# A change to a kernel

A Trainium2 kernel in Tile. Each change is traced through the code before it is run; then its result is given, and at the end why.

## The inputs

From the reference program:

~~~python
D_MODEL = 1024
BATCH = 1
SEQ = 1024
DEPTH = 1
GRID_W = 64
CTX_LEN = 256
HG_DK = 128
HG_WIDTH = D_MODEL // 2
HG_HEADS = HG_WIDTH // HG_DK
HG_CHUNK = 64
SC_WIDTH = D_MODEL // 4
SC_TAPS = 3
SG_WIDTH = D_MODEL // 4
SG_HEADS = 4
SG_HEAD_DIM = SG_WIDTH // SG_HEADS
SG_CHUNK = 128
MIX_WIDTH = HG_WIDTH + SC_WIDTH + SG_WIDTH
HG_STATE_COLS = 3 * HG_WIDTH
IN_COLS = 5 * HG_WIDTH + 3 * SC_WIDTH + 2 * SG_WIDTH
D_FF = 2816
N_MOD = 6
ALPHA = (2 * DEPTH) ** 0.25
BETA = (8 * DEPTH) ** -0.25
EPS = 1e-6
TINY = 1e-30
O_Q = 3 * HG_WIDTH
O_G = 4 * HG_WIDTH
O_SC = 5 * HG_WIDTH
O_SG = O_SC + 3 * SC_WIDTH
kernel_name = 'hybrid_hgrn2_shortconv_chunkmlp_dit'
F32 = jnp.float32
_first_inputs = setup_inputs
_narrow_inputs = setup_inputs
~~~

The reference program's inputs, by name, type and shape:

~~~text
x: float32 [1, 1024, 1024]
c: float32 [1, 1024]
ctx: float32 [1, 256, 1024]
c_ctx: float32 [1024]
ada_w: float32 [1, 1024, 6144]
ada_b: float32 [1, 6144]
w_in: float32 [1, 1024, 3840]
hg_lb: float32 [1, 2, 512]
hg_norm_g: float32 [1, 128]
sc_conv_w: float32 [1, 3, 256]
sg_ln_g: float32 [1, 256]
sg_ln_b: float32 [1, 256]
sg_w: float32 [1, 4, 128, 128]
sg_b: float32 [1, 4, 128]
w_out: float32 [1, 1024, 1024]
ln1_g: float32 [1, 1024]
ln1_b: float32 [1, 1024]
ffn_up: float32 [1, 1024, 5632]
ffn_conv_w: float32 [1, 3, 3, 2816]
ffn_conv_b: float32 [1, 2816]
ffn_down: float32 [1, 2816, 1024]
ln2_g: float32 [1, 1024]
ln2_b: float32 [1, 1024]
~~~

## The kernel

This version passes the check below. Parts that the changes do not touch are left out, as marked.

~~~python
from contextlib import ExitStack
import concourse.bass as bass
import concourse.tile as tile
from concourse import mybir
from concourse.masks import make_identity
F32 = mybir.dt.float32
F32R = mybir.dt.float32r
I32 = mybir.dt.int32
U8 = mybir.dt.uint8
AF = mybir.ActivationFunctionType
ALU = mybir.AluOpType
PSUM = bass.MemoryType.PSUM
DRAM = bass.MemoryType.DRAM
P = 128
T = 1024
D = 1024
TC = 256
KT = 8
NT = 8
DFF = 2816
FT = 22
H = 4
ALPHA = 2.0 ** 0.25
# ... lines 24 to 26 left out
ROWS, COLS = 16, 64
C_ADAB = 0
C_LB = 48
C_NG = 56
C_SCW = 57
C_CW = 63
C_CB = 63 + 9 * FT
C_N = C_CB + FT
# ... lines 35 to 40 stand in the diff
    def name(self, s):
        self.n += 1
        return f"{s}{self.n}"
    def S(self, shape=(1024,), dt=F32, nm="s"):
        return self.sp.tile([P, *shape], dt, tag="S", name=self.name(nm))
    def Wt(self, shape=(1024,), dt=F32R, nm="w"):
        return self.wp.tile([P, *shape], dt, tag="W", bufs=6, name=self.name(nm))
    def Rt(self, shape=(512,), nm="r"):
        return self.wp.tile([P, *shape], F32, tag="R", bufs=self.NR, name=self.name(nm))
    def bank(self, tag="A", shape=(512,)):
        return self.pp.tile([P, *shape], F32, tag=tag, bufs=4, name=self.name("ps" + tag))
    def small(self, shape, dt=F32, nm="sm", bufs=4):
        return self.cp.tile([P, *shape], dt, tag=nm, bufs=bufs, name=self.name(nm))
    def split(self, src, hi, lo):
        nc = self.nc
        nc.scalar.copy(hi, src)
        nc.vector.tensor_tensor(out=lo, in0=src, in1=hi.bitcast(F32), op=ALU.subtract)
    def load_unit(self, src, shape):
        hi, lo = self.Wt(shape, nm="wh"), self.Wt(shape, nm="wl")
        n = shape[0] // 2
        for i in range(2):
            c = slice(i * n, (i + 1) * n)
# ... lines 63 to 69 stand in the diff
    def mm3(self, out, lh, ll, rh, rl, first, last):
        mm = self.nc.tensor.matmul
        mm(out, lh, rh, start=first, stop=False)
        mm(out, lh, rl, start=False, stop=False)
        mm(out, ll, rh, start=False, stop=last)
    def rsqrt(self, y, v, n):
        nc = self.nc
        t = self.small([n], nm="nwt")
        yi = y.bitcast(I32)
        nc.vector.tensor_scalar(out=yi, in0=v.bitcast(I32), scalar1=1, scalar2=None, op0=ALU.logical_shift_right)
        nc.vector.tensor_scalar(out=yi, in0=yi, scalar1=-1, scalar2=0x5F3759DF, op0=ALU.mult, op1=ALU.add)
        for _ in range(3):
            nc.vector.tensor_tensor(out=t, in0=v, in1=y, op=ALU.mult)
            nc.vector.scalar_tensor_tensor(out=t, in0=t, scalar=-0.5, in1=y, op0=ALU.mult, op1=ALU.mult)
            nc.vector.scalar_tensor_tensor(out=y, in0=t, scalar=1.5, in1=y, op0=ALU.add, op1=ALU.mult)
    def ln_stats(self, tiles, tag):
        nc = self.nc
        n = len(tiles)
        mv = self.small([n, 2], nm=f"mv{tag}", bufs=2)
        for j, x in enumerate(tiles):
            st = self.small([2, 6], nm="bnst")
            for c in range(2):
                nc.vector.bn_stats(out=st[:, c, :], in_=x[:, c * 512:(c + 1) * 512])
            nc.vector.bn_aggr(out=mv[:, j, :], in_=st)
        ve = self.small([n], nm=f"ve{tag}", bufs=2)
        rs = self.small([n], nm=f"rs{tag}", bufs=2)
# ... lines 96 to 98 left out
    def normalise(self, dst, x, mv, rs, j):
        self.nc.vector.tensor_scalar(out=dst, in0=x, scalar1=mv[:, j, 0:1], scalar2=rs[:, j:j + 1],
                                     op0=ALU.subtract, op1=ALU.mult)
    def ada_col(self, j, sc, dst, tiles):
        nc = self.nc
        acc = self.small([2], nm="adaacc")
        n = D // len(tiles)
        for i, t in enumerate(tiles):
            nc.vector.tensor_tensor_reduce(out=t, in0=t, in1=sc[:, i * n:(i + 1) * n], scale=1.0,
                                           scalar=0.0 if i == 0 else acc[:, 0:1],
                                           op0=ALU.mult, op1=ALU.add, accum_out=acc[:, i:i + 1])
        acc = acc[:, len(tiles) - 1:len(tiles)]
        if (j // 8) in (1, 4):
            nc.vector.tensor_scalar(out=dst, in0=acc, scalar1=self.par[:, C_ADAB + j:C_ADAB + j + 1],
                                    scalar2=1.0, op0=ALU.add, op1=ALU.add)
        else:
            nc.vector.tensor_tensor(out=dst, in0=acc, in1=self.par[:, C_ADAB + j:C_ADAB + j + 1], op=ALU.add)
    def ada_load(self, j):
        ts = []
        for i in range(2):
            t = self.Rt()
            self.nc.sync.dma_start(t, self.a["ada"][j][:, i * 512:(i + 1) * 512])
            ts.append(t)
        return ts
    def build(self):
        tc, nc, a = self.tc, self.nc, self.a
        self.NR = 4
        with ExitStack() as ctx:
            self.cp = ctx.enter_context(tc.tile_pool(name="const", bufs=1))
            self.wp = ctx.enter_context(tc.tile_pool(name="wts", bufs=1))
            self.pp = ctx.enter_context(tc.tile_pool(name="psum", bufs=4, space=PSUM))
            self.dp = ctx.enter_context(tc.tile_pool(name="dram", bufs=1, space=DRAM))
            self.xnew = [self.dp.tile([P, D], F32, name=f"xnew{t}") for t in range(NT)]
            right = dict(side="right", reuse_waits="tile")
# ... lines 133 to 174 stand in the diff
        make_identity(nc, self.ident)
        self.ones = cp.tile([P, P], F32, name="ones")
        nc.gpsimd.memset(self.ones, 1.0)
        self.par = cp.tile([P, C_N], F32, name="par")
        nc.sync.dma_start(self.par, a["par"])
        self.mods = cp.tile([P, 48], F32, name="mods")
        self.cmods = cp.tile([P, 16], F32, name="cmods")
        self.s0 = cp.tile([P, H, 2, P], F32, name="s0")
        self.masks = cp.tile([P, 7, P], U8, name="masks")
        tmp = pool.tile([P, 4, P], I32, name="masktmp")
        ii, x, y = tmp[:, 0, :], tmp[:, 1, :], tmp[:, 2, :]
# ... lines 186 to 192 left out
        lb = self.par[:, C_LB:C_LB + 8]
        e = self.small([8], nm="lbe", bufs=1)
        r = self.small([8], nm="lbr", bufs=1)
        mx = self.small([8], nm="lbm", bufs=1)
        nc.vector.tensor_copy(mx, lb)
        nc.vector.tensor_tensor(out=e, in0=lb, in1=mx, op=ALU.subtract)
        nc.scalar.activation(e, e, AF.Exp)
        nc.vector.reciprocal(r, e)
        nc.vector.tensor_tensor(out=e, in0=e, in1=r, op=ALU.mult)
        self.lb = cp.tile([P, 8], F32, name="lb")
# ... lines 203 to 257 stand in the diff
            s = slice(g * 512, (g + 1) * 512)
            for kt in range(KT):
                self.mm3(banks[g], hi[:, kt, :], lo[:, kt, :], self.xh[kt][:, s], self.xl[kt][:, s], kt == 0, kt == KT - 1)
    def unit(self, ct):
        return self.load_unit(self.a["win"][ct], (KT, P))
    def proj(self, ct, tag="A"):
        u = self.unit(ct)
        b = [self.bank(tag) for _ in range(2)]
        self.proj_fm(u, b)
        return b
    def unit_tm(self, src):
        return [self.load_unit(src[i], (4, 256)) for i in range(2)]
    def proj_tm(self, src, xh, xl, ntt, evac):
        u = self.unit_tm(src)
        for t in range(ntt):
            if t % 2 == 0:
                b = self.bank("A", (2, 256))
            for kt in range(KT):
                hi, lo = u[kt // 4]
                lh, ll = xh(kt, t), xl(kt, t)
                self.mm3(b[:, t % 2, :], lh, ll, hi[:, kt % 4, :], lo[:, kt % 4, :],
                         kt == 0 and t % 2 == 0, kt == KT - 1 and t % 2 == 1)
            if t % 2 == 1:
                evac(t // 2, b)
# ... lines 282 to 319 stand in the diff
        self.proj_tm(self.a["wi"][i], xh, xl, NT,
                     lambda t2, b: self.nc.scalar.copy(vt[:, 2 * t2:2 * t2 + 2, :], b))
        return vt
    def scan_prep(self, s, h, zf, zb, zq):
        nc = self.nc
# ... lines 325 to 347 stand in the diff
        kq, F, Q, KD = s["kq"], s["F"], s["Q"], s["KD"]
        PT = s["PT"].rearrange("p (c t) -> p c t", t=P)
        for g in range(2):
            b = self.bank("B", (4, P))
            for c in range(4):
                t = slice((g * 4 + c) * P, (g * 4 + c + 1) * P)
                nc.tensor.matmul(b[:, c, :], KD[:, t], Q[:, t], start=c == 0, stop=c == 3)
            nc.scalar.copy(PT[:, g * 4:g * 4 + 4, :], b)
        for l in range(7):
            B = 1 << l
            n = T // (2 * B)
            A = self.S(nm="A")
            nc.scalar.copy(A.rearrange("p (n h b) -> p n h b", h=2, b=B),
                           strided(kq, 0, [[2 * B, n], [T + B, 2], [1, B]]))
            for g in range(2):
                b = self.bank("B", (4, P))
                for c in range(4):
                    t0 = (g * 4 + c) * P
                    nc.tensor.matmul(b[:, c, :], A[:, t0:t0 + P],
                                     strided(kq, 3 * T + t0, [[2 * B, P // (2 * B)], [B - T, 2], [1, B]]),
                                     start=c == 0, stop=c == 3)
                m = self.masks[:, l, :].rearrange("p (o t) -> p o t", o=1).broadcast_to([P, 4, P])
                nc.vector.copy_predicated(PT[:, g * 4:g * 4 + 4, :], m, b)
            fwd = strided(kq, 0, [[2 * T + B, 2], [2 * B, n], [1, B]])
            nc.vector.tensor_tensor(out=fwd, in0=fwd, in1=strided(F[0], B, [[-B, 2], [2 * B, n], [0, B]]), op=ALU.mult)
            bwd = strided(kq, T + B, [[2 * T - B, 2], [2 * B, n], [1, B]])
# ... lines 374 to 377 left out
    def scan_states(self, s, h, vt):
        nc = self.nc
        kq, F, PT = s["kq"], s["F"], s["PT"].rearrange("p (c t) -> p c t", t=P)
        hv = slice((h % 2) * P, (h % 2 + 1) * P)
        st = []
        for d in range(2):
# ... lines 384 to 397 left out
            order = range(NT) if d == 0 else range(NT - 1, -1, -1)
# ... lines 399 to 407 left out
        O = self.S((NT, P), nm="O")
        OSQ = self.S((NT, P), nm="OSQ")
        for g in range(2):
# ... lines 411 to 418 left out
            nc.scalar.activation(OSQ[:, g * 4:g * 4 + 4, :], O[:, g * 4:g * 4 + 4, :], AF.Square)
        b = self.bank("B", (8,))
        for c in range(NT):
            nc.tensor.matmul(b[:, c:c + 1], OSQ[:, c, :], self.ones[:, 0:1], start=c == 0, stop=c == NT - 1)
        ms, r = self.small([8], nm="rms", bufs=2), self.small([8], nm="rmr", bufs=2)
        nc.vector.tensor_scalar(out=ms, in0=b, scalar1=1.0 / P, scalar2=EPS, op0=ALU.mult, op1=ALU.add)
        self.rsqrt(r, ms, 8)
        b = self.pp.tile([8, P], F32, tag="B", bufs=4, name=self.name("rT"))
        nc.tensor.transpose(b, r, self.ident)
        rT = self.small([P], nm="diag", bufs=1)[0:8]
        nc.vector.tensor_copy(rT, b)
        for g in range(2):
            b = self.bank("B", (4, P))
            for c in range(4):
                k = g * 4 + c
                nc.tensor.matmul(b[:, c, :], self.ident[0:8, k:k + 1].broadcast_to([8, P]), rT, start=c == 0, stop=c == 3)
            o = O[:, g * 4:g * 4 + 4, :]
            nc.vector.tensor_tensor(out=o, in0=o, in1=b, op=ALU.mult)
        return O.rearrange("p c t -> p (c t)")
    def gate_head(self, O, h):
        nc = self.nc
        z = self.proj(16 + h)
        G = self.S(nm="G")
        for g in range(2):
            c = slice(g * 512, (g + 1) * 512)
# ... lines 444 to 453 stand in the diff
        xt = []
        for t in range(2):
            x = self.S(nm="ctx")
            nc.sync.dma_start(x, a["ctx"][t * P:(t + 1) * P])
            xt.append(x)
# ... lines 459 to 477 stand in the diff
                         lambda kt, t: cl[kt // 4][:, kt % 4, t * P:(t + 1) * P], 2,
                         lambda t2, b, i=i: nc.scalar.copy(vc[:, :, i * 256:(i + 1) * 256], b))
        for h in range(H):
            fk = self.S((2, 2, TC), nm="cfk")
            b = self.bank("A", (2, TC))
            for d in range(2):
                hi, lo = self.unit((1 + d) * 4 + h)
                for kt in range(KT):
                    self.mm3(b[:, d, :], hi[:, kt, :], lo[:, kt, :], ch[kt // 4][:, kt % 4, :], cl[kt // 4][:, kt % 4, :],
                             kt == 0 and d == 0, kt == KT - 1 and d == 1)
            nc.scalar.activation(fk[:, 0], b, AF.Sigmoid)
            nc.scalar.activation(fk[:, 1], b, AF.Sigmoid, scale=-1.0)
            dk = self.S((2, 512), nm="dk")
            dec = dk[:, 0, :].rearrange("p (d t) -> p d t", t=TC)
            for d in range(2):
                lb, oml = self.lb[:, d * 4 + h:d * 4 + h + 1], self.oml[:, d * 4 + h:d * 4 + h + 1]
# ... lines 494 to 500 stand in the diff
                    o = strided(dk, n - 1, [[-1, n]])
                    i0 = strided(fk, n, [[-1, n]])
                else:
                    nc.vector.memset(dec[:, 1, 0:1], 1.0)
                    o = strided(dk, TC + 1, [[1, n]])
                    i0 = strided(fk, TC, [[1, n]])
                nc.vector.tensor_tensor_scan(o, i0, i0, 1.0, ALU.mult, ALU.bypass)
                nc.vector.tensor_tensor(out=k, in0=k, in1=dec[:, d, :], op=ALU.mult)
            tp = self.bank("B", (4, P))
            for d in range(2):
                for j in range(2):
                    nc.tensor.transpose(tp[:, d * 2 + j, :], fk[:, 1, d, j * P:(j + 1) * P], self.ident)
            kt_ = dk[:, 1, :].rearrange("p (j k) -> p j k", k=P)
            nc.scalar.copy(kt_, tp)
            sp = self.bank("B", (2, P))
# ... lines 516 to 519 left out
            nc.scalar.copy(self.s0[:, h], sp)
    def short_conv(self):
        nc = self.nc
        res = []
        for f in range(2):
            y, cc, o = self.S(nm="scy"), self.S(nm="scc"), self.S(nm="sco")
            zc, zh = self.proj(22 + f), self.proj(24 + f)
            for g in range(2):
                s = slice(g * 512, (g + 1) * 512)
                nc.scalar.copy(cc[:, s], zc[g])
                nc.vector.tensor_tensor(out=y[:, s], in0=cc[:, s], in1=zh[g], op=ALU.mult)
            w = [self.par[:, C_SCW + f * 3 + i:C_SCW + f * 3 + i + 1] for i in range(3)]
            nc.scalar.activation(o, y, AF.Identity, scale=w[1])
            nc.vector.scalar_tensor_tensor(out=o[:, 1:T], in0=y[:, 0:T - 1], scalar=w[0], in1=o[:, 1:T], op0=ALU.mult, op1=ALU.add)
            nc.vector.scalar_tensor_tensor(out=o[:, 0:T - 1], in0=y[:, 1:T], scalar=w[2], in1=o[:, 0:T - 1], op0=ALU.mult, op1=ALU.add)
            zb = self.proj(20 + f)
            for g in range(2):
                s = slice(g * 512, (g + 1) * 512)
                nc.vector.tensor_tensor(out=o[:, s], in0=o[:, s], in1=zb[g], op=ALU.mult)
            res.append(o)
        return res
    def spatial_gate(self):
        nc, a = self.nc, self.a
        rows = self.S((2, 512), nm="sgrow")
# ... lines 544 to 551 left out
        xh, xl = self.x_tm()
        self.proj_tm(a["wv"], xh, xl, NT, lambda t2, b: nc.scalar.copy(VS[t2 // 2][:, (t2 % 2) * 2:(t2 % 2) * 2 + 2, :], b))
        sq = self.S((4, 256), nm="sgsq")
        for i in range(2):
            v = VS[i].rearrange("p t (h c) -> p (t h) c", c=64)
            q = sq.rearrange("p t (h c) -> p (t h) c", c=64)
            m, ve, rs = (self.small([16], nm=f"sg{x}", bufs=1) for x in "mvr")
            nc.vector.tensor_reduce(out=m, in_=v, axis=mybir.AxisListType.X, op=ALU.add)
            nc.vector.tensor_scalar(out=m, in0=m, scalar1=1.0 / 64, scalar2=None, op0=ALU.mult)
            bc = lambda x: x.rearrange("p (n o) -> p n o", o=1).broadcast_to([P, 16, 64])
            nc.vector.tensor_tensor(out=v, in0=v, in1=bc(m), op=ALU.subtract)
            nc.scalar.activation(q, v, AF.Square)
            nc.vector.tensor_reduce(out=ve, in_=q, axis=mybir.AxisListType.X, op=ALU.add)
            nc.vector.tensor_scalar(out=ve, in0=ve, scalar1=1.0 / 64, scalar2=EPS, op0=ALU.mult, op1=ALU.add)
            self.rsqrt(rs, ve, 16)
            nc.vector.tensor_tensor(out=v, in0=v, in1=bc(rs), op=ALU.mult)
            for j, op in ((0, ALU.mult), (1, ALU.add)):
                r = rows[:, j:j + 1, 0:256].broadcast_to([P, 4, 256])
                nc.vector.tensor_tensor(out=VS[i], in0=VS[i], in1=r, op=op)
        res = []
        for p in range(2):
            zu = self.proj(26 + p)
            o = self.S((NT, P), nm="sgo")
            for g in range(2):
                b = self.bank("B", (4, P))
                for c in range(4):
                    for hh in range(2):
                        hd = p * 2 + hh
                        nc.tensor.matmul(b[hh * 64:(hh + 1) * 64, c, :], VS[g][:, c, hd * 64:(hd + 1) * 64], wsb[:, hd, :],
                                         start=c == 0, stop=c == 3)
                og = o[:, g * 4:g * 4 + 4, :]
                nc.vector.tensor_tensor(out=og, in0=b, in1=wsb[:, 4 + p:5 + p, :].broadcast_to([P, 4, P]), op=ALU.add)
# ... lines 584 to 592 stand in the diff
                k = g * 4 + j
                dg = self.small([P], nm="diag", bufs=1)
                nc.vector.tensor_scalar(out=dg, in0=self.ident, scalar1=self.mods[:, m * 8 + k:m * 8 + k + 1], scalar2=None, op0=ALU.mult)
                nc.tensor.matmul(b[:, j, :], self.ones, dg, start=j == 0, stop=j == 3)
            nc.scalar.copy(row[:, g * 512:(g + 1) * 512], b.rearrange("p c t -> p (c t)"))
        return row
    def row(self, name):
# ... lines 600 to 629 stand in the diff
                self.split(self.mix[kt][:, t * P:(t + 1) * P], mh[:, kt, :], ml[:, kt, :])
            banks = [self.bank("A") for _ in range(2)]
            for c in range(2):
# ... lines 633 to 648 stand in the diff
            for j in range(4):
                kt = q * 4 + j
                nc.tensor.transpose(tp[:, j, :], xn[:, kt * P:(kt + 1) * P], self.ident)
            for j in range(4):
                kt = q * 4 + j
                nc.scalar.activation(xn[:, kt * P:(kt + 1) * P], tp[:, j, :], AF.Identity,
                                     scale=self.mods[:, 32 + kt:33 + kt], bias=self.mods[:, 24 + kt:25 + kt])
            for j2 in range(2):
                k2 = q * 2 + j2
                v = xn[:, k2 * 256:(k2 + 1) * 256].rearrange("p (k t) -> p k t", t=P)
                self.split(v, self.x2[k2][0][g][:, :, c], self.x2[k2][1][g][:, :, c])
    def ffn_up(self, up):
        nc, a = self.nc, self.a
        for f in range(FT):
            h = self.h[f]
            asb = up.tile([P, T], F32, tag="a", bufs=2, name=self.name("a"))
            za = self.proj2(a["wup"][f], "A")
            cw = lambda i, j: self.par[:, C_CW + f * 9 + i * 3 + j:C_CW + f * 9 + i * 3 + j + 1]
            for g in range(2):
                s = slice(g * 512, (g + 1) * 512)
                nc.scalar.activation(h[:, s], za[g], AF.Identity, scale=cw(1, 1), bias=self.par[:, C_CB + f:C_CB + f + 1])
                nc.scalar.copy(asb[:, s], za[g])
            a3, h3 = (x.rearrange("p (r c) -> p r c", c=COLS) for x in (asb, h))
            for i in range(3):
                for j in range(3):
# ... lines 674 to 679 left out
                    nc.vector.scalar_tensor_tensor(out=o, in0=a3[:, r0 + di:r1 + di, c0 + dj:c1 + dj], scalar=cw(i, j), in1=o,
                                                   op0=ALU.mult, op1=ALU.add)
            nc.scalar.activation(h, h, AF.Gelu)
            zg = self.proj2(a["wup"][FT + f], "B")
            for g in range(2):
                s = slice(g * 512, (g + 1) * 512)
                nc.vector.tensor_tensor(out=h[:, s], in0=h[:, s], in1=zg[g], op=ALU.mult)
    def proj2(self, src, tag):
        hi, lo = self.load_unit(src, (KT, P))
        banks = [self.bank(tag) for _ in range(2)]
        for g in range(2):
            for kt in range(KT):
                xh, xl = (self.x2[kt // 2][p][g][:, kt % 2, :] for p in range(2))
                self.mm3(banks[g], hi[:, kt, :], lo[:, kt, :], xh, xl, kt == 0, kt == KT - 1)
# ... lines 694 to 701 stand in the diff
            def work(t, f, hh, wh, wl):
                s = slice(t * P, (t + 1) * P)
                for c in range(2):
# ... lines 705 to 712 stand in the diff
                hh = dn.tile([P, 2, 512], F32R, tag="dh", bufs=4, name=self.name("dh"))
                self.split(self.h[f][:, g * 512:(g + 1) * 512], hh[:, 0, :], hh[:, 1, :])
                if f < FT - LAST:
                    for t in range(4):
# ... lines 717 to 731 stand in the diff
    c = np.ascontiguousarray
    w = x["w_in"][0]
    fm = w.reshape(KT, P, 30, P).transpose(2, 1, 0, 3)
    tm = lambda m: c(m.reshape(2, 4, P, -1, 256).transpose(3, 0, 2, 1, 4))
    up = x["ffn_up"][0].reshape(KT, P, 2 * FT, P).transpose(2, 1, 0, 3)
    w0 = np.stack([w[:, o:o + P].reshape(KT, P, P) for o in (512, 1024, 1536)], axis=2).reshape(KT, P, 384)
    col = lambda v: v.reshape(-1, P).T
    cw = x["ffn_conv_w"][0].reshape(9, FT, P).transpose(2, 1, 0).reshape(P, 9 * FT)
# ... lines 740 to 742 left out
    r = dict(
        x=x["x"][0], c=x["c"].reshape(1, D), ctx=x["ctx"][0], c_ctx=x["c_ctx"].reshape(1, D),
        ada=x["ada_w"][0].T.reshape(48, P, D), par=par, win=fm, w0=w0, wi=tm(w[:, 0:512]), wv=tm(w[:, 3584:3840])[0],
        sg_w=x["sg_w"][0].transpose(2, 0, 1), sg_b=x["sg_b"][0], sg_ln_g=x["sg_ln_g"].reshape(1, 256),
        sg_ln_b=x["sg_ln_b"].reshape(1, 256), w_out=x["w_out"][0], wup=up, w_down=x["ffn_down"][0],
        ln1_g=x["ln1_g"].reshape(1, D), ln1_b=x["ln1_b"].reshape(1, D),
        ln2_g=x["ln2_g"].reshape(1, D), ln2_b=x["ln2_b"].reshape(1, D))
# ... lines 750 to 764 left out
~~~

## The check

Each version is built for the chip and then run in the instruction-level simulator with its race detector on. The run must end, and the outputs must be finite and agree with the reference within bounds. A version can fail by a data race, a semaphore race, a deadlock, NaN or inf, wrong values, a read of memory that it has not written, or a refusal by the build. The simulator fills memory that was never written with NaN and refuses most reads of bytes that still belong to an earlier tile. Tile gives a tile its slot at its first write; tiles of one tag take their slots in the order in which the code first writes them, while other ready work may be reordered; a deadlock over slots is found when the kernel is built.

## Change 1, to the kernel above

~~~diff
--- before.py
+++ after.py
@@ -35,6 +35,7 @@
 def strided(t, off, dims):
     return bass.AP(t.tensor, t.offset + off, [list(t.ap[0])] + [list(d) for d in dims])
 class Builder:
+    AHEAD = 1200
     def __init__(self, tc, a, out):
         self.tc, self.nc, self.a, self.out = tc, tc.nc, a, out
         self.n = 0
@@ -63,7 +64,7 @@
             self.load_split(src[:, c], hi[:, c], lo[:, c], (n, shape[1]))
         return hi, lo
     def load_split(self, src, hi, lo, shape=(512,)):
-        with self.tc.high_priority():
+        with self.tc.high_priority(self.AHEAD):
             raw = self.Rt(shape)
             self.nc.sync.dma_start(raw, src)
             self.split(raw, hi, lo)
@@ -133,42 +134,42 @@
             left = dict(side="left", reuse_waits="tile")
             with tc.tile_pool(name="tmp", bufs=1, **left) as pool:
                 self.consts(pool)
+            self.kp = ctx.enter_context(tc.tile_pool(name="scan", bufs=1, **left))
             with ExitStack() as mid:
                 self.sp = mid.enter_context(tc.tile_pool(name="s", bufs=15, **right))
                 with tc.tile_pool(name="xm", bufs=1, **left) as xp:
                     self.xh = [xp.tile([P, T], F32R, name=f"xh{k}") for k in range(KT)]
                     self.xl = [xp.tile([P, T], F32R, name=f"xl{k}") for k in range(KT)]
-                    with tc.tile_pool(name="start", bufs=1, **left) as st:
-                        z0 = self.startup(st)
-                    with tc.tile_pool(name="scan", bufs=1, **left) as kp:
-                        self.kp = kp
-                        self.mixers(z0)
-                self.x2p = tc.tile_pool(name="xm2a", bufs=1, **left)
-                x2p = self.x2p.__enter__()
-                self.x2 = [[[None] * 2 for _ in range(2)] for _ in range(4)]
-                for k2 in range(4):
-                    for p in range(2):
-                        self.x2[k2][p][0] = x2p.tile([P, 2, 512], F32R, name=f"x2_{k2}{p}0")
+                    self.mixers(self.startup())
+                x2p = tc.tile_pool(name="xm2a", bufs=1, **left)
+                self.alloc_x2(x2p.__enter__(), 0)
                 with tc.tile_pool(name="wout", bufs=1, **left) as op:
                     self.out_proj(op)
             x2q = tc.tile_pool(name="xm2b", bufs=1, **left)
-            x2p2 = x2q.__enter__()
-            for k2 in range(4):
-                for p in range(2):
-                    self.x2[k2][p][1] = x2p2.tile([P, 2, 512], F32R, name=f"x2_{k2}{p}1")
+            self.alloc_x2(x2q.__enter__(), 1)
             with tc.tile_pool(name="ln1b", bufs=1, **left) as lp:
                 for t in range(4, 8):
-                    xn = lp.tile([P, D], F32, tag="xn", bufs=2, name=self.name("xn"))
+                    xn = lp.tile([P, D], F32, tag="xn", bufs=3, name=self.name("xn"))
                     nc.sync.dma_start(xn, self.xnew[t])
                     self.modulate2(lp, xn, t)
             with tc.tile_pool(name="h", bufs=1, **right) as hp:
-                self.h = [hp.tile([P, T], F32, name=f"h{f}") for f in range(FT)]
+                hk = [self.kp.tile([P, 4, T], F32, tag="kq", bufs=2, name=f"hk{i}") for i in range(2)]
+                hk.append(self.kp.tile([P, 2, T], F32, tag="vt", bufs=1, name="hk2"))
+                self.h = [hk[f // 4][:, f % 4, :] for f in range(10)]
+                self.h += [hp.tile([P, T], F32, name=f"h{f}") for f in range(10, FT)]
+                self.gate5 = self.gate_row(5, hp.tile([P, D], F32, name="gate5"))
                 with tc.tile_pool(name="up", bufs=1, **left) as up:
                     self.ffn_up(up)
                 x2q.__exit__(None, None, None)
-                self.x2p.__exit__(None, None, None)
+                x2p.__exit__(None, None, None)
                 with tc.tile_pool(name="down", bufs=1, **left) as dn:
                     self.ffn_down(dn)
+    def alloc_x2(self, pool, g):
+        if g == 0:
+            self.x2 = [[[None] * 2 for _ in range(2)] for _ in range(4)]
+        for k2 in range(4):
+            for p in range(2):
+                self.x2[k2][p][g] = pool.tile([P, 2, 512], F32R, name=f"x2_{k2}{p}{g}")
     def consts(self, pool):
         nc, a, cp = self.nc, self.a, self.cp
         self.ident = cp.tile([P, P], F32, name="ident")
@@ -203,55 +204,70 @@
         self.oml = cp.tile([P, 8], F32, name="oml")
         nc.vector.tensor_tensor(out=self.lb, in0=e, in1=e, op=ALU.subtract)
         nc.vector.tensor_scalar(out=self.oml, in0=self.lb, scalar1=-1.0, scalar2=1.0, op0=ALU.mult, op1=ALU.add)
-    def startup(self, st):
+    def startup(self):
         nc, a, tc = self.nc, self.a, self.tc
-        xt = []
         self.sc = self.S(nm="silc")
         nc.sync.dma_start(self.sc, a["c"].broadcast_to([P, D]))
-        for t in range(NT):
-            x = self.S(nm="x")
-            nc.sync.dma_start(x, a["x"][t * P:(t + 1) * P])
-            xt.append(x)
-        sg = st.tile([P, D], F32, tag="v", bufs=2, name="sg")
+        xt = [self.S(nm="x") for _ in range(NT)]
+        for t in range(4):
+            nc.sync.dma_start(xt[t], a["x"][t * P:(t + 1) * P])
+        adat = self.kp.tile([P, 4, D], F32, tag="kq", bufs=2, name="adat")
+        misc = self.kp.tile([P, 4, T], F32, tag="kq", bufs=2, name="misc")
+        w0 = self.kp.tile([P, 4, 512], F32R, tag="vt", bufs=1, name="w0")
+        sg = misc[:, 0, :]
+        vs = [misc[:, 1, i * 512:(i + 1) * 512] for i in range(2)]
         nc.scalar.activation(sg, self.sc, AF.Sigmoid)
         nc.vector.tensor_tensor(out=self.sc, in0=self.sc, in1=sg, op=ALU.mult)
-        for g in range(2):
+        def norm(g):
             mv, rs = self.ln_stats(xt[4 * g:4 * g + 4], "x")
+            nm = self.small([4], nm="nmr", bufs=2)
+            nc.vector.scalar_tensor_tensor(out=nm, in0=mv[:, :, 0], scalar=-1.0, in1=rs, op0=ALU.mult, op1=ALU.mult)
             for j in range(4):
-                self.normalise(xt[4 * g + j], xt[4 * g + j], mv, rs, j)
-        acc = [[self.bank("A") for _ in range(2)], [self.bank("A") for _ in range(2)],
-               [self.bank("B") for _ in range(2)]]
+                x = xt[4 * g + j]
+                nc.scalar.activation(x, x, AF.Identity, scale=rs[:, j:j + 1], bias=nm[:, j:j + 1])
+        def load(kt):
+            ada = []
+            for m in range(2):
+                t = adat[:, (2 * kt + m) % 4, :]
+                nc.sync.dma_start(t, a["ada"][m * 8 + kt])
+                ada.append(t)
+            raw = misc[:, 2 + kt % 2, 0:384]
+            nc.sync.dma_start(raw, a["w0"][kt])
+            return ada, raw
+        def prep(ada, raw):
+            for m in range(2):
+                self.ada_col(m * 8 + kt, self.sc, self.mods[:, m * 8 + kt:m * 8 + kt + 1], [ada[m]])
+            wh, wl = (w0[:, kt % 2 * 2 + i, 0:384] for i in range(2))
+            self.split(raw, wh, wl)
+            return wh, wl
+        acc = [[self.bank("A"), None], [self.bank("A"), None], [self.bank("A"), None]]
+        def products(kt, g, wh, wl):
+            self.to_feature_major(vs[(2 * kt + g) % 2], xt, kt, self.mods[:, 8 + kt:9 + kt], self.mods[:, kt:kt + 1],
+                                  self.xh[kt], self.xl[kt], g)
+            s = slice(g * 512, (g + 1) * 512)
+            for i in range(3):
+                c = slice(i * P, (i + 1) * P)
+                self.mm3(acc[i][g], wh[:, c], wl[:, c], self.xh[kt][:, s], self.xl[kt][:, s], kt == 0, kt == KT - 1)
+        norm(0)
         for kt in range(KT):
-            for m in range(2):
-                t = st.tile([P, D], F32, tag="ada", bufs=4, name=self.name("ada"))
-                nc.sync.dma_start(t, a["ada"][m * 8 + kt])
-                self.ada_col(m * 8 + kt, self.sc, self.mods[:, m * 8 + kt:m * 8 + kt + 1], [t])
-            raw = st.tile([P, 384], F32, tag="wr", bufs=3, name=self.name("wr"))
-            nc.sync.dma_start(raw, a["w0"][kt])
-            wh = st.tile([P, 384], F32R, tag="wh", bufs=3, name=self.name("w0h"))
-            wl = st.tile([P, 384], F32R, tag="wl", bufs=3, name=self.name("w0l"))
-            self.split(raw, wh, wl)
-            self.to_feature_major(st, xt, kt, self.mods[:, 8 + kt:9 + kt], self.mods[:, kt:kt + 1],
-                                  self.xh[kt], self.xl[kt], T)
-            for g in range(2):
-                s = slice(g * 512, (g + 1) * 512)
-                for i in range(3):
-                    c = slice(i * P, (i + 1) * P)
-                    self.mm3(acc[i][g], wh[:, c], wl[:, c], self.xh[kt][:, s], self.xl[kt][:, s], kt == 0, kt == KT - 1)
+            ar = load(kt)
+            w = prep(*ar)
+            products(kt, 0, *w)
+            if kt == 0:
+                for t in range(4, 8):
+                    nc.sync.dma_start(xt[t], a["x"][t * P:(t + 1) * P])
+                norm(1)
+                acc[0][1], acc[1][1], acc[2][1] = self.bank("A"), self.bank("B"), self.bank("B")
+            products(kt, 1, *w)
         return acc
-    def to_feature_major(self, pool, xt, kt, scale, shift, hi, lo, n):
-        nc = self.nc
-        v = pool.tile([P, n], F32, tag="v", bufs=2, name=self.name("v"))
-        per = 512 // P
-        for g in range(0, n // P, per):
-            m = min(per, n // P - g)
-            tp = self.bank("B")
-            for j in range(m):
-                nc.tensor.transpose(tp[:, j * P:(j + 1) * P], xt[g + j][:, kt * P:(kt + 1) * P], self.ident)
-            s = slice(g * P, (g + m) * P)
-            nc.scalar.activation(v[:, s], tp[:, :m * P], AF.Identity, scale=scale, bias=shift)
-            nc.scalar.copy(hi[:, s], v[:, s])
-            nc.vector.tensor_tensor(out=lo[:, s], in0=v[:, s], in1=hi[:, s].bitcast(F32), op=ALU.subtract)
+    def to_feature_major(self, v, xt, kt, scale, shift, hi, lo, g):
+        nc = self.nc
+        tp = self.bank("B")
+        for j in range(4):
+            nc.tensor.transpose(tp[:, j * P:(j + 1) * P], xt[4 * g + j][:, kt * P:(kt + 1) * P], self.ident)
+        s = slice(g * 512, (g + 1) * 512)
+        nc.scalar.activation(v, tp, AF.Identity, scale=scale, bias=shift)
+        self.split(v, hi[:, s], lo[:, s])
     def proj_fm(self, unit, banks):
         hi, lo = unit
         for g in range(2):
@@ -282,38 +298,40 @@
     def x_tm(self):
         return (lambda kt, t: self.xh[kt][:, t * P:(t + 1) * P]), (lambda kt, t: self.xl[kt][:, t * P:(t + 1) * P])
     def mixers(self, z0):
-        nc = self.nc
         heads = [dict() for _ in range(H)]
         O = [None] * H
+        cx = self.ctx_prep()
         self.scan_prep(heads[0], 0, *z0)
         self.scan_levels(heads[0])
         vt = self.v_pair(0)
-        z1 = [self.proj(4 + 1), self.proj(8 + 1), self.proj(12 + 1, "B")]
-        self.scan_prep(heads[1], 1, *z1)
+        self.scan_prep(heads[1], 1, *self.z_head(1))
         self.scan_levels(heads[1])
-        self.ctx_states()
+        self.ctx_states(*cx)
         O[0] = self.scan_states(heads[0], 0, vt)
         O[1] = self.scan_states(heads[1], 1, vt)
-        z2 = [self.proj(4 + 2), self.proj(8 + 2), self.proj(12 + 2, "B")]
-        self.scan_prep(heads[2], 2, *z2)
+        self.scan_prep(heads[2], 2, *self.z_head(2))
         self.scan_levels(heads[2])
         vt = self.v_pair(1)
         O[2] = self.scan_states(heads[2], 2, vt)
-        z3 = [self.proj(4 + 3), self.proj(8 + 3), self.proj(12 + 3, "B")]
-        self.scan_prep(heads[3], 3, *z3)
+        self.scan_prep(heads[3], 3, *self.z_head(3))
         self.scan_levels(heads[3])
+        for h in range(2):
+            self.gate_head(O[h], h)
+        self.more_mods(16, 28)
+        sc = self.short_conv()
         O[3] = self.scan_states(heads[3], 3, vt)
-        self.more_mods()
-        sc = self.short_conv()
+        self.gate_head(O[2], 2)
+        self.more_mods(28, 48)
         sg = self.spatial_gate()
-        for h in range(H):
-            self.gate_head(O[h], h)
+        self.gate_head(O[3], 3)
         self.mix = O + sc + sg
-    def more_mods(self):
-        nc = self.nc
-        for j in range(16, 48):
-            with self.tc.high_priority():
-                self.ada_col(j, self.sc, self.mods[:, j:j + 1], self.ada_load(j))
+    def z_head(self, h):
+        return [self.proj(4 + h), self.proj(8 + h), self.proj(12 + h)]
+    def more_mods(self, j0, j1):
+        for j in range(j0, j1):
+            t = self.S(nm="ada")
+            self.nc.sync.dma_start(t, self.a["ada"][j])
+            self.ada_col(j, self.sc, self.mods[:, j:j + 1], [t])
     def v_pair(self, i):
         vt = self.kp.tile([P, NT, 256], F32, tag="vt", bufs=1, name=self.name("vt"))
         xh, xl = self.x_tm()
@@ -325,23 +343,23 @@
         kq = self.kp.tile([P, 4, T], F32, tag="kq", bufs=2, name=self.name("kq"))
         F = [self.S(nm="F") for _ in range(2)]
         Q, KD, PT = self.S(nm="Q"), self.S(nm="KD"), self.S(nm="PT")
+        oml = [self.oml[:, d * 4 + h:d * 4 + h + 1] for d in range(2)]
         for d, z in enumerate((zf, zb)):
-            lb, oml = self.lb[:, d * 4 + h:d * 4 + h + 1], self.oml[:, d * 4 + h:d * 4 + h + 1]
             for g in range(2):
                 c = slice(g * 512, (g + 1) * 512)
                 nc.scalar.activation(F[d][:, c], z[g], AF.Sigmoid)
                 nc.scalar.activation(kq[:, d, c], z[g], AF.Sigmoid, scale=-1.0)
-            nc.vector.tensor_scalar(out=F[d], in0=F[d], scalar1=oml, scalar2=lb, op0=ALU.mult, op1=ALU.add)
+            nc.scalar.activation(F[d], F[d], AF.Identity, scale=oml[d], bias=self.lb[:, d * 4 + h:d * 4 + h + 1])
             nc.vector.tensor_scalar(out=F[d], in0=F[d], scalar1=TINY, scalar2=None, op0=ALU.max)
-            nc.vector.tensor_scalar(out=kq[:, d, :], in0=kq[:, d, :], scalar1=oml, scalar2=None, op0=ALU.mult)
         for g in range(2):
             c = slice(g * 512, (g + 1) * 512)
             nc.scalar.activation(kq[:, 2, c], zq[g], AF.Sigmoid)
             nc.vector.scalar_tensor_tensor(out=Q[:, c], in0=zq[g], scalar=QSCALE, in1=kq[:, 2, c],
                                            op0=ALU.mult, op1=ALU.mult)
-        nc.vector.tensor_tensor(out=KD, in0=kq[:, 0, :], in1=kq[:, 1, :], op=ALU.add)
+        nc.scalar.activation(KD, kq[:, 1, :], AF.Identity, scale=oml[1])
+        nc.vector.scalar_tensor_tensor(out=KD, in0=kq[:, 0, :], scalar=oml[0], in1=KD, op0=ALU.mult, op1=ALU.add)
         for d in range(2):
-            nc.vector.tensor_tensor(out=kq[:, 2 + d, :], in0=Q, in1=F[d], op=ALU.mult)
+            nc.vector.scalar_tensor_tensor(out=kq[:, 2 + d, :], in0=Q, scalar=oml[d], in1=F[d], op0=ALU.mult, op1=ALU.mult)
         s.update(kq=kq, F=F, Q=Q, KD=KD, PT=PT)
     def scan_levels(self, s):
         nc = self.nc
@@ -444,10 +462,11 @@
             nc.scalar.activation(G[:, c], z[g], AF.Sigmoid)
             nc.vector.tensor_tensor(out=G[:, c], in0=z[g], in1=G[:, c], op=ALU.mult)
         nc.vector.scalar_tensor_tensor(out=O, in0=O, scalar=self.par[:, C_NG:C_NG + 1], in1=G, op0=ALU.mult, op1=ALU.mult)
-    def ctx_states(self):
+    def ctx_prep(self):
         nc, a = self.nc, self.a
         scc = self.S(nm="silcc")
-        sg = self.S(nm="sgc")
+        v = self.S((4, TC), nm="cv")
+        sg = v.rearrange("p k t -> p (k t)")
         nc.sync.dma_start(scc, a["c_ctx"].broadcast_to([P, D]))
         nc.scalar.activation(sg, scc, AF.Sigmoid)
         nc.vector.tensor_tensor(out=scc, in0=scc, in1=sg, op=ALU.mult)
@@ -459,19 +478,20 @@
         mv, rs = self.ln_stats(xt, "c")
         for j in range(2):
             self.normalise(xt[j], xt[j], mv, rs, j)
-        for j in range(16):
-            self.ada_col(j, scc, self.cmods[:, j:j + 1], self.ada_load(j))
         ch = [self.S((4, TC), F32R, nm="ch") for _ in range(2)]
         cl = [self.S((4, TC), F32R, nm="cl") for _ in range(2)]
-        v = self.S((4, TC), nm="cv")
         for kt in range(KT):
+            for j in (kt, 8 + kt):
+                self.ada_col(j, scc, self.cmods[:, j:j + 1], self.ada_load(j))
             tp = self.bank("B")
             for j in range(2):
                 nc.tensor.transpose(tp[:, j * P:(j + 1) * P], xt[j][:, kt * P:(kt + 1) * P], self.ident)
             vv = v[:, kt % 4, :]
             nc.scalar.activation(vv, tp[:, :TC], AF.Identity, scale=self.cmods[:, 8 + kt:9 + kt], bias=self.cmods[:, kt:kt + 1])
-            nc.scalar.copy(ch[kt // 4][:, kt % 4, :], vv)
-            nc.vector.tensor_tensor(out=cl[kt // 4][:, kt % 4, :], in0=vv, in1=ch[kt // 4][:, kt % 4, :].bitcast(F32), op=ALU.subtract)
+            self.split(vv, ch[kt // 4][:, kt % 4, :], cl[kt // 4][:, kt % 4, :])
+        return ch, cl
+    def ctx_states(self, ch, cl):
+        nc, a = self.nc, self.a
         vc = self.S((2, 512), nm="vc")
         for i in range(2):
             self.proj_tm(a["wi"][i], lambda kt, t: ch[kt // 4][:, kt % 4, t * P:(t + 1) * P],
@@ -494,7 +514,6 @@
                 f, k = fk[:, 0, d, :], fk[:, 1, d, :]
                 nc.vector.tensor_scalar(out=f, in0=f, scalar1=oml, scalar2=lb, op0=ALU.mult, op1=ALU.add)
                 nc.vector.tensor_scalar(out=f, in0=f, scalar1=TINY, scalar2=None, op0=ALU.max)
-                nc.vector.tensor_scalar(out=k, in0=k, scalar1=oml, scalar2=None, op0=ALU.mult)
                 n = TC - 1
                 if d == 0:
                     nc.vector.memset(dec[:, 0, n:TC], 1.0)
@@ -584,9 +603,10 @@
                 nc.vector.tensor_tensor(out=og, in0=og, in1=zu[g].rearrange("p (c t) -> p c t", t=P), op=ALU.mult)
             res.append(o.rearrange("p c t -> p (c t)"))
         return res
-    def gate_row(self, m):
-        nc = self.nc
-        row = self.Wt((D,), F32, nm="gate")
+    def gate_row(self, m, row=None):
+        nc = self.nc
+        if row is None:
+            row = self.Wt((D,), F32, nm="gate")
         for g in range(2):
             b = self.bank("B", (4, P))
             for j in range(4):
@@ -600,30 +620,32 @@
         r = self.Wt((D,), F32, nm="row")
         self.nc.sync.dma_start(r, self.a[name].broadcast_to([P, D]))
         return r
-    def residual_ln(self, y, x, banks, gate, lng, lnb, tmp):
-        nc = self.nc
-        for c in range(2):
-            s = slice(c * 512, (c + 1) * 512)
-            nc.vector.tensor_tensor(out=tmp[:, s], in0=banks[c], in1=gate[:, s], op=ALU.mult)
-        nc.vector.scalar_tensor_tensor(out=y, in0=x, scalar=ALPHA, in1=tmp, op0=ALU.mult, op1=ALU.add)
+    def ln_rows(self, y, lng, lnb):
+        nc = self.nc
         mv, rs = self.ln_stats([y], "t")
-        self.normalise(tmp, y, mv, rs, 0)
-        nc.vector.tensor_tensor(out=y, in0=tmp, in1=lng, op=ALU.mult)
-        nc.vector.tensor_tensor(out=y, in0=y, in1=lnb, op=ALU.add)
+        nc.vector.scalar_tensor_tensor(out=y, in0=y, scalar=mv[:, 0, 0:1], in1=lng, op0=ALU.subtract, op1=ALU.mult)
+        nc.vector.scalar_tensor_tensor(out=y, in0=y, scalar=rs[:, 0:1], in1=lnb, op0=ALU.mult, op1=ALU.add)
     def out_proj(self, op):
         nc, a = self.nc, self.a
         gate, lng, lnb = self.gate_row(2), self.row("ln1_g"), self.row("ln1_b")
-        wh, wl = [], []
-        for kt in range(KT):
-            h, l = op.tile([P, D], F32R, name=f"woh{kt}"), op.tile([P, D], F32R, name=f"wol{kt}")
+        order = [0, 1, 4, 5, 2, 6, 7, 3]
+        wh, wl = {}, {}
+        big = [self.kp.tile([P, 4, D], F32R, tag="kq", bufs=2, name=self.name("wok")) for _ in range(2)]
+        big.append(self.kp.tile([P, 2, D], F32R, tag="vt", bufs=1, name=self.name("wov")))
+        for i, kt in enumerate(order):
+            if i < 5:
+                wh[kt], wl[kt] = big[i // 2][:, 2 * (i % 2), :], big[i // 2][:, 2 * (i % 2) + 1, :]
+            else:
+                wh[kt], wl[kt] = op.tile([P, D], F32R, name=f"woh{kt}"), op.tile([P, D], F32R, name=f"wol{kt}")
             for c in range(2):
                 c = slice(c * 512, (c + 1) * 512)
-                self.load_split(a["w_out"][kt * P:(kt + 1) * P, c], h[:, c], l[:, c])
-            wh.append(h)
-            wl.append(l)
-        order = [4, 5, 6, 7, 0, 1, 2, 3]
+                with self.tc.high_priority(self.AHEAD):
+                    raw = self.Rt()
+                    nc.sync.dma_start(raw, a["w_out"][kt * P:(kt + 1) * P, c])
+                    nc.vector.tensor_tensor(out=raw, in0=raw, in1=gate[:, c], op=ALU.mult)
+                    self.split(raw, wh[kt][:, c], wl[kt][:, c])
         for t in range(NT):
-            x = op.tile([P, D], F32, tag="lx", bufs=1, name=self.name("lx"))
+            x = op.tile([P, D], F32, tag="lx", bufs=2, name=self.name("lx"))
             nc.sync.dma_start(x, a["x"][t * P:(t + 1) * P])
             mh, ml = self.S((KT, P), F32R, nm="mh"), self.S((KT, P), F32R, nm="ml")
             for kt in order:
@@ -633,16 +655,21 @@
                 s = slice(c * 512, (c + 1) * 512)
                 for kt in order:
                     self.mm3(banks[c], mh[:, kt, :], ml[:, kt, :], wh[kt][:, s], wl[kt][:, s], kt == order[0], kt == order[-1])
-            tmp, y = self.S(nm="lt"), self.S(nm="ly")
-            self.residual_ln(y, x, banks, gate, lng, lnb, tmp)
+            y = self.S(nm="ly")
+            for c in range(2):
+                s = slice(c * 512, (c + 1) * 512)
+                nc.vector.scalar_tensor_tensor(out=y[:, s], in0=x[:, s], scalar=ALPHA, in1=banks[c], op0=ALU.mult, op1=ALU.add)
+            self.ln_rows(y, lng, lnb)
             nc.sync.dma_start(self.xnew[t], y)
             if t < 4:
                 self.modulate2(None, y, t)
     def modulate2(self, pool, y, t):
         nc = self.nc
-        xn = self.S(nm="lz") if pool is None else pool.tile([P, D], F32, tag="lz", bufs=2, name=self.name("lz"))
+        xn = self.S(nm="lz") if pool is None else pool.tile([P, D], F32, tag="lz", bufs=3, name=self.name("lz"))
         mv, rs = self.ln_stats([y], "t")
-        self.normalise(xn, y, mv, rs, 0)
+        nm = self.small([1], nm="nmt", bufs=2)
+        nc.vector.scalar_tensor_tensor(out=nm, in0=mv[:, :, 0], scalar=-1.0, in1=rs, op0=ALU.mult, op1=ALU.mult)
+        nc.scalar.activation(xn, y, AF.Identity, scale=rs, bias=nm)
         g, c = t // 4, slice((t % 4) * P, (t % 4 + 1) * P)
         for q in range(2):
             tp = self.bank("B", (4, P))
@@ -694,8 +721,8 @@
         return banks
     def ffn_down(self, dn):
         nc, a = self.nc, self.a
-        gate, lng, lnb = self.gate_row(5), self.row("ln2_g"), self.row("ln2_b")
-        LAST = 3
+        LAST = 4
+        rows = None
         for g in range(2):
             banks = [[self.bank("A" if t < 2 else "B") for _ in range(2)] for t in range(4)]
             late = []
@@ -705,8 +732,11 @@
                     cs = slice(c * 512, (c + 1) * 512)
                     self.mm3(banks[t][c], hh[:, 0, s], hh[:, 1, s], wh[:, cs], wl[:, cs], f == 0, f == FT - 1)
             for f in range(FT):
-                wh = dn.tile([P, D], F32R, tag="dwh", bufs=4, name=self.name("dwh"))
-                wl = dn.tile([P, D], F32R, tag="dwl", bufs=4, name=self.name("dwl"))
+                if g == 0 and f < 3:
+                    wh, wl = self.Wt(nm="dwh"), self.Wt(nm="dwl")
+                else:
+                    wh = dn.tile([P, D], F32R, tag="dwh", bufs=5, name=self.name("dwh"))
+                    wl = dn.tile([P, D], F32R, tag="dwl", bufs=5, name=self.name("dwl"))
                 for c in range(2):
                     c = slice(c * 512, (c + 1) * 512)
                     self.load_split(a["w_down"][f * P:(f + 1) * P, c], wh[:, c], wl[:, c])
@@ -717,15 +747,21 @@
                         work(t, f, hh, wh, wl)
                 else:
                     late.append((f, hh, wh, wl))
+            if rows is None:
+                rows = self.gate5, self.row("ln2_g"), self.row("ln2_b")
+            gate, lng, lnb = rows
             for t in range(4):
                 for f, hh, wh, wl in late:
                     work(t, f, hh, wh, wl)
                 tt = g * 4 + t
                 x = dn.tile([P, D], F32, tag="fx", bufs=2, name=self.name("fx"))
                 nc.sync.dma_start(x, self.xnew[tt])
-                tmp = dn.tile([P, D], F32, tag="ft", bufs=2, name=self.name("ft"))
                 y = dn.tile([P, D], F32, tag="fy", bufs=2, name=self.name("fy"))
-                self.residual_ln(y, x, banks[t], gate, lng, lnb, tmp)
+                for c in range(2):
+                    s = slice(c * 512, (c + 1) * 512)
+                    nc.vector.tensor_tensor(out=y[:, s], in0=banks[t][c], in1=gate[:, s], op=ALU.mult)
+                    nc.vector.scalar_tensor_tensor(out=y[:, s], in0=x[:, s], scalar=ALPHA, in1=y[:, s], op0=ALU.mult, op1=ALU.add)
+                self.ln_rows(y, lng, lnb)
                 nc.sync.dma_start(self.out[tt * P:(tt + 1) * P], y)
 def layout(x):
     import numpy as np
~~~

### Trace

1. The diff, in order.
- `AHEAD = 1200` is passed to `high_priority` in `load_split`.
- Pool `scan` (`kq` 2 × 16 KiB, `vt` 8 KiB) now stays open to the end. `start` is gone. `xn` and `lz` go to 3 slots. Ten `h` rows sit in `kq`/`vt`; `gate5` is a new tile.
- `startup` uses `adat`, `misc`, `w0`, with acc banks 4 A + 2 B.
- `mixers` is reordered. `z_head` takes three A pairs. `more_mods` uses tag S.
- `scan_prep` moves `oml` from k to q; `ctx_states` drops it from k.
- `ctx_prep` is split off. `residual_ln` becomes `ln_rows`. `w_out` is scaled by the gate.
- `ffn_down` has LAST 4, `dwh`/`dwl` 5 slots, and the first three f in tag W.

2. Space, in KiB per partition. W is 24 and R is 8, so `wts` is 32; `scan` is 40.
- Mixers: 32 + 40 + S 60 + xm 64 = 196.
- out_proj: 32 + 40 + 60 + xm2a 32 + wout (6 × 4 + lx 8 = 32) = 196.
- ffn_up: 32 + 40 + x2 64 + h 12 × 4 + gate5 4 + a 8 = 196.
- ffn_down: 32 + 40 + 52 + (dh 16 + dwh 20 + dwl 20 + fx 8 + fy 8 = 72) = 196.
- The const pool: ident 512, ones 512, par 1132 padded to 1152, mods 192, cmods 64, s0 4096, masks 896, lb and oml 64, lbe/lbr/lbm 96, nwt 256, the nine stats tags 576, bnst 256, adaacc 128, rms and rmr 128, diag 512, sg 192, plus new `nmr` and `nmt` 128. That is 9760 bytes.
- 196 × 1024 + 9760 = 210464. The Trainium skill's SBUF page leaves about 208 KiB, or 212992. The margin is about 2,300 bytes, and the mixers phase already held 196 before. Left-out lines could add small tiles, but the passing mixers phase had the same total less 128 bytes.

3. Pool nesting on the left: scan, xm in and out, xm2a, wout in and out, xm2b, ln1b in and out, up in and out, then `x2q.__exit__`, `x2p.__exit__`, down. Every exit is of the top pool. On the right, S closes before `h` opens. The stack order holds.

4. Startup slots. The first write of a `kq` tile is `nc.scalar.activation(sg, ...)` into `misc`; then `load(0)` writes `adat`. There are two slots for two tiles. `adat` index (2kt+m)%4 is 0,1 at kt=0, 2,3 at kt=1, and 2,3 at kt=7. `raw` alternates rows 2 and 3, and `w0` alternates pairs 0,1 and 2,3. Each reuse is a WAR inside one tile, which dependency tracking orders. `prep` reads `kt` as a free variable; it is the loop variable of `startup` and is set before the call. Columns 384 to 511 are never written; is any read? Every slice ends at 384, so no.

5. Startup banks. Three A acc banks are written at kt=0, g=0; then `acc[0][1]` takes the fourth A, and `acc[1][1]`, `acc[2][1]` take two B. `to_feature_major` rotates over the other two B. For g=1, x tiles 4 to 7 are loaded and `norm(1)` is issued before `products(0, 1, ...)`, so `xt[4..7]` is written before its transposes. The normalisation x·rs + (−mean·rs) equals the old form; `nm` is [P,4] from `mv[:, :, 0]` and `rs`.

6. `ctx_prep` runs while z0 still holds 4 A and 2 B. It uses only B, with two free, so it proceeds. `sg` is a view of `cv`, consumed by the product with `scc` before `vv` overwrites it. `cmods` columns kt and 8+kt are written just before the activation that reads them.

7. `z_head`: six A tiles with four slots. Can the zq matmul wait for ever? Its banks come free when zf's two readers, the `F[d]` and `kq[:, d, c]` sigmoids, are done. Those need zf, a `kq` slot and S slots only, never zq. Head 1 takes the second `kq` slot, and heads 2 and 3 take slots freed by `scan_states` of heads 0 and 1, which precede them. The waiting matmul is not ahead of any PE work that the sigmoids need, beyond zf itself. No cycle exists.

8. S, 15 slots, by liveness. Startup: `sc` + 8 x. `ctx_prep` adds 8, making 17, but the x tiles are released by startup's transposes, which depend on nothing of ctx. After it: `sc`, `ch` 2, `cl` 2 = 5. Head 0 at its peak is 10 plus A; kept are F 2 and PT, giving 8. Head 1: 13 plus A = 14. Then 11 held; `ctx_states` needs `vc`, `fk`, `dk` = 14. That fits.

9. S at `scan_states(3)`: `sc`, O0 to O2, F 2, PT, two conv results = 9, leaving 6. Before the change 7 were held there. The printed lines take O and OSQ; allocations in lines 384 to 407 are left out, so the peak cannot be formed. Two state tiles and a transposed-k tile would fit, but that is a guess about unseen lines. This stays an open risk, not a finding.

10. The `oml` move. The score uses kq[0] with kq[2] and kq[1] with kq[3]: `strided(kq, 0, [.., [T + B, 2], ..])` takes rows 0 and 1, and the moving operand starts at row 3 and steps B−T to row 2. So each direction's factor meets its own k once, on the contracted partition. KD carries both factors and Q none. The states and `s0` lose the factor alike, and kq[2+d] restores it on reading. Also, in `consts`, `mx` is a copy of `lb`, so e = 1 and `lb` = e − e = 0, `oml` = 1: values cannot move here.

11. Reordered gates. `gate_head(O[0..2])` changes O in place after its `scan_states`, and O is otherwise read only through `self.mix`. `more_mods(16, 28)` and `(28, 48)` cover all columns before `gate_row(2)` (16 to 23), `modulate2` (24 to 39) and `gate_row(5)` (40 to 47). `sc` is live until the second call.

12. `out_proj`. For i = 0..4 the hi and lo rows are big0 0,1; big0 2,3; big1 0,1; big1 2,3; big2 0,1: all distinct. `order` is a permutation of 0..7, starts with start=True at 0 and stops at 3. Gate scaling of w_out's columns equals scaling the product, so y = ALPHA·x + bank is the same value. `gate` is emitted before the raw product. The wok tiles wait for heads 2 and 3's `kq`, which does not depend on them. `ln_rows` gives ((y−mean)·g)·rs + b, with statistics read before the in-place write. At most one PSUM tensor input per Vector instruction is kept, which the Trainium skill's PSUM page requires.

13. `h` rows: f = 0..7 in the two hk tiles, 8 and 9 in hk2 rows 0 and 1, f ≥ 10 at list positions 10..21. The wok readers finish first by slot release. `rearrange` on a contiguous row is legal.

14. `ffn_down`. At g=0, f=0..2 takes 6 W slots and f=3..21 uses `dwh`. `late` is f=18..21: 4 of 5 `dwh` and all 4 `dh`. The g=1, f=0 `dh` tile must wait for a late tile. Late work for g=0 needs only its own tiles and banks, so it ends and frees them. R can fill with g=1 raws, but late work and evacuation use `fx`, `fy` and W rows, not R. The rows take W slots whose f=0..2 work is already in the loop. No cycle.

15. Weighing. Values, orders, lifetimes and space all close on printed lines. The riskiest new access is the zq projection into a fifth and sixth A bank, closed by the zf sigmoids being independent of zq. What remains is the S peak in unseen lines of `scan_states(3)` and the narrow space margin. The forecast is a pass.

Verdict before the run: it passes the check (chance of passing: 82 in 100).

### Result

The version passed the check.

## Why change 1 passed

A near version deadlocked:

~~~text
DeadlockException: Deadlock detected!
Tile diag1292_9899 (needed by I-9900, InstTensorScalarPtr from kernel.py::613) is waiting for a slot of tag 'diag' of pool 'const' (bufs=1); all of that tag's slots are held by diag1291_9896.
Tile fx1316_10059 (needed by I-10060, InstDMACopy from kernel.py::763) is waiting for a slot of tag 'fx' of pool 'down' (bufs=2); all of that tag's slots are held by fx1302_9951, fx1309_10005.
Tile psB1290_9895 (needed by I-9898, InstMatmult from kernel.py::614) is waiting for a slot of tag 'B' of pool 'psum' (bufs=4); all of that tag's slots are held by psB1149_9103, psB1150_9104, psB1151_9105, psB1152_9106.
[cut]
~~~

From that version to this one (the hunks that bear on the fault; one other is left out):

~~~diff
--- before.py
+++ after.py
@@ -158,4 +158,5 @@
                 self.h = [hk[f // 4][:, f % 4, :] for f in range(10)]
                 self.h += [hp.tile([P, T], F32, name=f"h{f}") for f in range(10, FT)]
+                self.gate5 = self.gate_row(5, hp.tile([P, D], F32, name="gate5"))
                 with tc.tile_pool(name="up", bufs=1, **left) as up:
                     self.ffn_up(up)
@@ -321,5 +322,5 @@
         O[3] = self.scan_states(heads[3], 3, vt)
         self.gate_head(O[2], 2)
-        self.more_mods(28, 40)
+        self.more_mods(28, 48)
         sg = self.spatial_gate()
         self.gate_head(O[3], 3)
@@ -603,7 +604,8 @@
             res.append(o.rearrange("p c t -> p (c t)"))
         return res
-    def gate_row(self, m):
-        nc = self.nc
-        row = self.Wt((D,), F32, nm="gate")
+    def gate_row(self, m, row=None):
+        nc = self.nc
+        if row is None:
+            row = self.Wt((D,), F32, nm="gate")
         for g in range(2):
             b = self.bank("B", (4, P))
@@ -754,5 +749,5 @@
                     late.append((f, hh, wh, wl))
             if rows is None:
-                rows = self.gate_row(5), self.row("ln2_g"), self.row("ln2_b")
+                rows = self.gate5, self.row("ln2_g"), self.row("ln2_b")
             gate, lng, lnb = rows
             for t in range(4):
~~~

The tightest place is the end of the first g pass in `ffn_down`. There `banks` holds all four A and all four B banks, and each is freed only by the evacuation that multiplies by `gate`.

The near version called `self.gate_row(5)` at `if rows is None:`, and `gate_row` takes `self.bank("B", (4, P))`. The message shows the cycle: psB1290, needed by InstMatmult I-9898, waits while psB1149 to psB1152 hold all four B slots. Those are the accumulators of t = 2 and 3; their release needs the row that psB1290 is to make. The other waits follow: diag1292 waits for diag1291, whose matmul cannot run, and fx1316 waits for two fx tiles whose evacuation also needs the row.

This version fills the row before `ffn_up` with `self.gate_row(5, hp.tile([P, D], F32, name="gate5"))`, when no down-projection bank exists; `more_mods(28, 48)` makes its columns 40 to 47 in time. Later, `rows = self.gate5, ...` takes no bank, and the two `row` calls are DMA loads. The kernel before the change was protected by calling `gate_row(5)` at the head of `ffn_down`, ahead of `banks`.

The deciding rule, from the code and message: a bank needed to make an operand of the evacuation must not wait on banks which that evacuation frees.

On a chip. No chip run of this version is shown, and a pass in the simulator leaves that open.

The trace in hindsight. The forecast was right. Step 14 decided the down projection through tags W, R, `dh` and `dwh`, and those counts recompute. It left out the B banks and where `gate` is made; step 11 came nearest, with columns "40 to 47" ready before `gate_row(5)`. So the riskiest place was closed only in part; step 15 put it at the zq projection instead. Step 9 rested on left-out lines and said so; step 2 allowed for unseen small tiles. The pass settles both in the builder: S did not deadlock and the space fitted.

To carry over. When a helper that takes a PSUM bank is moved behind an accumulation loop, count that tag's banks still held at the call and check whether releasing any of them needs the helper's result.
